# A change to a kernel

A Trainium2 kernel in raw Bass. Each change is traced through the code before it is run; then its result is given, and at the end why.

## The inputs

From the reference program:

~~~python
D_MODEL = 2048
BATCH = 1
SEQ = 256
DEPTH = 2
DEC_BATCH = 8
DEC_SEQ = 4
PAST_LEN = 2048
PAGE_SIZE = 128
MIX_WIDTH = D_MODEL
SWA_WIDTH = MIX_WIDTH // 2
RET_WIDTH = MIX_WIDTH - SWA_WIDTH
SWA_HEADS = 8
SWA_KV_HEADS = 2
SWA_HEAD_DIM = SWA_WIDTH // SWA_HEADS
WINDOW = 128
BLOCK = WINDOW
RET_HEADS = 4
RET_KEY_DIM = RET_WIDTH // RET_HEADS
RET_VAL_DIM = RET_WIDTH // RET_HEADS
RET_CHUNK = 128
ROPE_BASE = 10000.0
N_BUCKETS = 32
MAX_DISTANCE = 128
EPS = 1e-6
_FF_RAW = -(-8 * D_MODEL // 3)
D_FF = -(-_FF_RAW // 256) * 256
_SEG = (SWA_HEADS * SWA_HEAD_DIM, SWA_KV_HEADS * SWA_HEAD_DIM, SWA_KV_HEADS * SWA_HEAD_DIM,
        RET_HEADS * RET_KEY_DIM, RET_HEADS * RET_KEY_DIM, RET_HEADS * RET_VAL_DIM, RET_WIDTH)
IN_COLS = sum(_SEG)
SPLITS = tuple(int(s) for s in np.cumsum(_SEG)[:-1])
kernel_name = "hymba_swa_sink_retention_decode_step"
_drawn_inputs = setup_inputs
def setup_inputs(seed: int = 0) -> dict:
    key = jax.random.key(seed)
    ks = jax.random.split(key, 16)
    f32 = jnp.float32
    kv_shape = (DEPTH, DEC_BATCH, WINDOW, SWA_KV_HEADS, SWA_HEAD_DIM)
    return {
        "x_prompt": jax.random.normal(ks[0], (BATCH, SEQ, D_MODEL), f32),
        "x_sample": jax.random.normal(ks[1], (DEC_BATCH, DEC_SEQ, D_MODEL), f32),
        "cache_k_win": jax.random.normal(ks[2], kv_shape, f32),
        "cache_v_win": jax.random.normal(ks[3], kv_shape, f32),
        "state_ret": 0.5 * jax.random.normal(ks[4], (DEPTH, DEC_BATCH, RET_HEADS, RET_KEY_DIM, RET_VAL_DIM), f32),
        "rel_bias": 0.5 * jax.random.normal(ks[5], (N_BUCKETS, SWA_HEADS), f32),
        "w_in": jax.random.normal(ks[6], (DEPTH, D_MODEL, IN_COLS), f32) * D_MODEL ** -0.5,
        "sinks": 0.5 * jax.random.normal(ks[7], (DEPTH, SWA_HEADS), f32),
        "w_o": jax.random.normal(ks[8], (DEPTH, MIX_WIDTH, D_MODEL), f32) * MIX_WIDTH ** -0.5,
        "norm_mix": 1.0 + 0.05 * jax.random.normal(ks[9], (DEPTH, D_MODEL), f32),
        "norm_ffn": 1.0 + 0.05 * jax.random.normal(ks[10], (DEPTH, D_MODEL), f32),
        "w_gate_up": jax.random.normal(ks[11], (DEPTH, D_MODEL, 2 * D_FF), f32) * D_MODEL ** -0.5,
        "w_down": jax.random.normal(ks[12], (DEPTH, D_FF, D_MODEL), f32) * D_FF ** -0.5,
        "norm_final": 1.0 + 0.05 * jax.random.normal(ks[13], (D_MODEL,), f32),
    }
def setup_inputs(seed=0):
    import zlib
    import numpy as np
    out = dict(_drawn_inputs(seed))
    spreads = {}
    factors = {'sinks': 6.715}
    for name, (base, spread) in spreads.items():
        noise = np.random.default_rng([zlib.crc32(name.encode()), seed]).standard_normal(out[name].shape)
        drawn = base * np.exp(spread * noise) if base else spread * noise
        out[name] = __import__('jax').numpy.asarray(drawn.astype(out[name].dtype))
    for name, factor in factors.items():
        out[name] = (out[name] * factor).astype(out[name].dtype)
    return out
~~~

## The kernel

This version passes the check below. Parts that the changes do not touch are left out, as marked.

~~~python
from contextlib import ExitStack
import concourse.bass as bass
from concourse import mybir
F32 = mybir.dt.float32
F32R = mybir.dt.float32r
ACT = mybir.ActivationFunctionType
ALU = mybir.AluOpType
AX = mybir.AxisListType
P = 128
D_MODEL = 2048
DEPTH = 2
NP = 256
# ... lines 13 to 15 left out
T = NP + NS
KT = D_MODEL // P
D_FF = 5632
FT = D_FF // P
HEADS = 8
KV = 2
WIN = 128
RH = 4
# ... lines 24 to 28 left out
R_IN, R_O, R_FFN, R_DOWN = 0, 22, 30, 74
ROUNDS = 98
P_IN, P_O, P_FFN, P_DOWN = 0, 22, 30, 74
PAIRS_PER_ACC = 41
FULL = (4, 4, 4, 4)
DOWN_ROUNDS = (FULL, FULL, (4, 4, 2, 2))
CREDIT = 2
LEAD = 3
XLEN = 3 * P
# ... lines 38 to 44 left out
TABLE_COLS = _at
# ... lines 46 to 57 left out
def use_number(name, layer, group=0):
# ... lines 59 to 62 left out
    at = layer * (pre + RH * grp + post) + names.index(name)
    if part == "group":
        return at + group * grp + pre
    if part == "post":
        return at + pre + RH * grp
    return at
def hybrid_trunk(nc, xT, cache_k, cache_v, state, rel_bias, w_in, sinks, sinksT, w_o, gainsT, w_gate_up,
                 w_down, tables, onehot, yT, new_kp, new_vp, new_rp, new_ks, new_vs, new_rs):
    bias_rows = nc.dram_tensor("bias_rows", (HEADS, P, XLEN), F32)
    with ExitStack() as ctx:
        def sb(name, shape, dt=F32):
            return ctx.enter_context(nc.sbuf_tensor(name, shape, dt))
        def sem(name):
            return ctx.enter_context(nc.semaphore(name))
        x_res = sb("x_res", [P, KT, T])
        xg_hi = sb("xg_hi", [P, KT, T], F32R)
        xg_lo = sb("xg_lo", [P, KT, T], F32R)
# ... lines 80 to 82 left out
        cst = sb("cst", [P, TABLE_COLS])
        gains = sb("gains", [P, 2 * DEPTH + 1, KT])
        sink_p = sb("sink_p", [P, DEPTH, HEADS])
        sink_s = sb("sink_s", [64, DEPTH])
# ... lines 87 to 89 left out
        pair_tmp = sb("pair_tmp", [P, 2, T])
        kT = sb("kT", [P, KV, T])
# ... lines 92 to 95 left out
        cat_hi = sb("cat_hi", [P, KT, T], F32R)
        cat_lo = sb("cat_lo", [P, KT, T], F32R)
        scratch0 = nc.sbuf_base
        hid_hi = sb("hid_hi", [P, FT - KT, T], F32R)
        hid_lo = sb("hid_lo", [P, FT - KT, T], F32R)
        scratch_end = nc.sbuf_base
        at = [scratch0]
        def over(name, shape, dt=F32):
            size = 4
            for n in shape[1:]:
                size *= n
            t = nc.alloc_sbuf_tensor_at(name, shape, dt, offset=at[0])
            at[0] += (size + 31) // 32 * 32
            assert at[0] <= scratch_end, (name, at[0] - scratch_end)
            return t
        setup_hot = nc.alloc_sbuf_tensor_at("setup_hot", [33, XLEN + HEADS + DEPTH], F32, offset=scratch0)
        setup_rows = nc.alloc_sbuf_tensor_at("setup_rows", [HEADS, XLEN + DEPTH], F32, offset=scratch0 + 2048)
        qT = over("qT", [P, HEADS, T])
        biasT = over("biasT", [P, 2, NP])
        kc = over("kc", [P, 2, PAIR])
        vc = over("vc", [P, 2, PAIR])
        kcT = over("kcT", [P, 4, P])
# ... lines 118 to 123 left out
        q_rot = over("q_rot", [P, 2, T])
        vr = over("vr", [P, 2, T])
        rot_tmp = over("rot_tmp", [P, 2, T])
        gate = over("gate", [P, 2, T])
# ... lines 128 to 133 left out
        q_dec = over("q_dec", [P, 2, NS])
        q_head = over("q_head", [P, 2, NP])
        probs = [over(f"probs{h}", [P, NP + P]) for h in range(2)]
        pT = over("pT", [P, NP + P])
        stats = over("stats", [P, 24])
        st = over("st", [P, 2 * DB, PAIR])
        ps = ctx.enter_context(nc.psum_tensor("ps", [P, 8, 512], F32))
        acc = [ps[:, 0:2, 0:T], ps[:, 2:4, 0:T]]
        def bank(name, cols, parts=P, c0=0, p0=0):
            return ps[p0:p0 + parts, BANK_OF[name], c0:c0 + cols]
        def table(name, parts=P):
            a, b = TABLES[name]
            return cst[0:parts, a:b]
        ident, ones, eps, cos, sin = (table(n) for n in ("ident", "ones", "eps", "cos", "sin"))
# ... lines 148 to 159 stand in the diff
        x_new = sem("x_new")
        xg_hi_ready = sem("xg_hi_ready")
# ... lines 162 to 202 left out
        setup_done = sem("setup_done")
        setup_filled = sem("setup_filled")
        rows_ready = sem("rows_ready")
        rows_stored = sem("rows_stored")
        setup_loaded = sem("setup_loaded")
        bias_s_loaded = sem("bias_s_loaded")
# ... lines 209 to 214 stand in the diff
            e.wait_ge(bank_read[BANK_OF[name]], use_number(name, layer, group) + 1)
        def copied(e, name, layer, group=0):
            e.wait_ge(bank_read[BANK_OF[name]], use_number(name, layer, group) + 2)
        def steady(e):
            e.sem_inc(waited, 1)
# ... lines 220 to 231 stand in the diff
                for s in range(chunks):
                    j = 2 * s + 1
                    sp.wait_ge(split_ready[j % 4], 2 * r + j // 4 + 1)
                    src = view[:, bass.ds(layer, 1), kt:kt + sizes[s], bass.ds(col, PAIR)]
                    sp.dma_start(raw[s][:, 0:sizes[s], :],
                                 src.rearrange("p l t n -> p (l t) n")).then_inc(raw_loaded[s], 16)
                    kt += sizes[s]
            with sp.Fori(0, DEPTH) as layer:
# ... lines 240 to 242 left out
                with sp.Fori(0, 4) as i:
                    load_round(r0 + 2 + i, w_in, layer, i * PAIR)
                with sp.Fori(0, RH) as g:
                    for n, col in enumerate((IN_KR, IN_QR, IN_VR, IN_GR)):
                        load_round(r0 + 6 + g * 4 + n, w_in, layer, g * PAIR + col)
                with sp.Fori(0, 8) as i:
                    load_round(r0 + R_O + i, w_o, layer, i * PAIR)
                with sp.Fori(0, FT // 2) as i:
                    load_round(r0 + R_FFN + i * 2, w_gate_up, layer, i * PAIR)
                    load_round(r0 + R_FFN + i * 2 + 1, w_gate_up, layer, i * PAIR + D_FF)
                with sp.Fori(0, 8) as i:
                    for n, sizes in enumerate(DOWN_ROUNDS):
                        load_round(r0 + R_DOWN + i * 3 + n, w_down, layer, i * PAIR, 16 * n, sizes)
            load_round(DEPTH * ROUNDS, w_in, 0, 0, chunks=2)
        @block.scalar
        def _(act):
            def split(r, j0, j1, sizes=FULL):
                for j in range(j0, j1):
                    s, q, n = j // 2, j % 4, sizes[j // 2] // 2
                    act.wait_ge(raw_loaded[s], r * 16 + 16)
                    act.wait_ge(ring_used[q], 2 * r + j // 4 + 1)
                    nc.scalar.activation(w_hi[q][:, 0:n, :], raw[s][:, n * (j % 2):n * (j % 2) + n, :],
                                         ACT.Copy).then_inc(hi_ready[q], 1)
# ... lines 266 to 280 stand in the diff
                                     scale=1.0 / D_MODEL).then_inc(bank_read[BANK_OF[name]], 1)
            def copy_out(dst, name, cols, parts=P, c0=0, done=True):
                ins = nc.scalar.activation(dst, bank(name, cols, parts, c0), ACT.Copy)
# ... lines 284 to 298 stand in the diff
                rms("rms_mix", layer)
                split(r0 + 1, LEAD, 7)
# ... lines 301 to 304 left out
                act.drain().then_inc(tok_ready, 1)
# ... lines 306 to 313 left out
                act.drain().then_inc(tok_ready, 1)
# ... lines 315 to 317 left out
                split(r0 + 6, 0, LEAD)
                with act.Fori(0, RH) as g:
# ... lines 320 to 324 left out
                    for h in range(2):
                        nc.scalar.activation(q_head[:, h:h + 1, :], qT[:, bass.ds(g + 4 * h, 1), 0:NP], ACT.Copy)
                    for h in range(2):
                        src = qT[:, 4 * h:4 * h + 4, bass.ds(g * 2 * DT + NP, 2 * DT)]
                        ins = nc.scalar.activation(
                            samp_q[:, 32 * h:32 * h + 32].rearrange("p (b h t) -> p b h t", b=2, h=4),
                            src.rearrange("p h (b t) -> p b h t", b=2), ACT.Copy)
# ... lines 332 to 357 left out
                    nc.scalar.activation(stats[0:64, 23:24], stats[0:64, 21:22], ACT.Exp,
                                         bias=sink_s[:, bass.ds(layer, 1)]).then_inc(samp_exp, 1)
# ... lines 360 to 375 left out
                    ins.then_inc(bank_read[BANK_OF["kr_tok"]], 1)
# ... lines 377 to 409 left out
                    act.drain().then_inc(rp_ready, 1)
                    act.wait_ge(gate_raw, done + 1)
                    nc.scalar.activation(gate[:], gate[:], ACT.Silu).then_inc(gate_ready, 1)
                    filled(act, "gnorm", layer, g)
                    nc.scalar.activation(rot_tmp[:, 0, :], bank("gnorm", T), ACT.Sqrt, bias=eps,
                                         scale=1.0 / PAIR).then_inc(bank_read[BANK_OF["gnorm"]], 1)
                    act.wait_ge(mixed_ready, done + 1)
                    steady(act)
                    nc.scalar.activation(cat_hi[:, bass.ds(g * 2 + HEADS, 2), :], vr[:],
                                         ACT.Copy).then_inc(cat_hi_ready, 1)
# ... lines 420 to 430 left out
                def gate_up(i, t_hi, first=False):
                    r = r0 + R_FFN + i * 2
                    n = layer * (FT // 2) + i
                    if not first:
                        split_on(r)
                    split(r + 1, LEAD, 4)
                    act.wait_ge(ffn_gate, n + 1)
                    nc.scalar.activation(pair_tmp[:], pair_tmp[:], ACT.Silu).then_inc(ffn_silu, 1)
                    split(r + 1, 4, 8)
                    split(r + 2, 0, LEAD)
                    act.wait_ge(hid_ready32, n + 1)
                    steady(act)
                    nc.scalar.activation(t_hi, pair_tmp[:], ACT.Copy).then_inc(hid_hi_ready, 1)
                gate_up(0, cat_hi[:, 0:2, :], first=True)
                with act.Fori(1, KT // 2) as i:
                    gate_up(i, cat_hi[:, bass.ds(i * 2, 2), :])
                with act.Fori(0, (FT - KT) // 2) as i:
                    gate_up(i + KT // 2, hid_hi[:, bass.ds(i * 2, 2), :])
                with act.Fori(0, 4) as i:
                    for c in range(2):
                        r = r0 + R_DOWN + i * 6 + 3 * c
                        split(r, LEAD, 8)
                        split(r + 1, 0, 8)
                        split(r + 2, 0, 8, DOWN_ROUNDS[2])
                        split(r + 3, 0, LEAD)
                        n = layer * 16 + 8 + i * 2 + c
                        act.wait_ge(x_new, n + 1)
                        residual_pair(i * 4 + 2 * c, layer * 2 + 2, n + 8)
            rms("rms_mix", DEPTH)
            for i in range(4):
                act.wait_ge(y_ready, 4 * i + 4)
                act.dma_start(yT.rearrange("(t p) n -> p t n", p=P)[:, 4 * i:4 * i + 4, :],
                              x_res[:, 4 * i:4 * i + 4, :]).then_inc(out_stored, 16)
            act.wait_ge(out_stored, 64)
        @block.vector
        def _(dve):
            def split(r, j0, j1, sizes=FULL):
                for j in range(j0, j1):
                    s, q, n = j // 2, j % 4, sizes[j // 2] // 2
                    dve.wait_ge(hi_ready[q], 2 * r + j // 4 + 1)
                    nc.vector.tensor_tensor(w_lo[q][:, 0:n, :], raw[s][:, n * (j % 2):n * (j % 2) + n, :],
                                            w_hi[q][:, 0:n, :].bitcast(F32),
                                            ALU.subtract).then_inc(split_ready[q], 1)
# ... lines 474 to 481 stand in the diff
                    ins = nc.vector.scalar_tensor_tensor(
                        xg_lo[:, bass.ds(t + c, 1), :], x_res[:, bass.ds(t + c, 1), :],
                        gains[:, norm, bass.ds(t + c, 1)],
                        xg_hi[:, bass.ds(t + c, 1), :].bitcast(F32), ALU.mult, ALU.subtract)
                ins.then_inc(xg_ready, 1)
            def reciprocal_std(name, layer):
                copied(dve, name, layer)
                nc.vector.reciprocal(rstd[:], rstd[:])
# ... lines 490 to 524 stand in the diff
                            dve.wait_ge(group_loaded, done * 48 + 48)
                        s = stats[:, 12 * h:12 * h + 12]
# ... lines 527 to 529 left out
                        nc.vector.scalar_tensor_tensor(probs[h][:, P:P + NP], bank(f"s{h}", NP, P, P), SCALE,
                                                       biasT[:, h, :], ALU.mult,
                                                       ALU.add).then_inc(bank_read[BANK_OF[f"s{h}"]], 1)
                        dve.drain()
                        nc.vector.tensor_reduce(s[:, 0:1], probs[h][:, 0:P], AX.X, ALU.max)
                        nc.vector.tensor_reduce(s[:, 1:2], probs[h][:, P:P + NP], AX.X, ALU.max)
                        dve.drain()
                        nc.vector.tensor_scalar(s[:, 2:4], s[:, 0:2], s[:, 10:11], -1.0, ALU.max,
                                                ALU.mult).then_inc(negmax_ready, 1)
                    def normalise(h):
# ... lines 540 to 542 left out
                        dve.drain()
                        nc.vector.reciprocal(s[:, 0:2], s[:, 8:10])
                        dve.drain()
# ... lines 546 to 548 left out
                    def rotate(x):
                        dve.drain()
                        nc.vector.tensor_tensor(rot_tmp[:], x[:], over_pair(cos), ALU.mult)
                        nc.vector.tensor_tensor(pair_tmp[:], x[:], over_pair(sin), ALU.mult)
                        dve.drain()
                        nc.vector.tensor_tensor(x[:, 0, :], rot_tmp[:, 0, :], pair_tmp[:, 1, :], ALU.subtract)
                        return nc.vector.tensor_tensor(x[:, 1, :], pair_tmp[:, 0, :], rot_tmp[:, 1, :], ALU.add)
                    def head_lo(h):
                        dve.wait_ge(cat_hi_ready, done * 4 + h + 1)
                        nc.vector.tensor_tensor(cat_lo[:, bass.ds(g + 4 * h, 1), 0:NP], bank(f"pv{h}", NP).unsqueeze(1),
                                                cat_hi[:, bass.ds(g + 4 * h, 1), 0:NP].bitcast(F32),
                                                ALU.subtract).then_inc(bank_read[BANK_OF[f"pv{h}"]], 1)
                    split(r, 3, 7)
                    scores(0)
                    split(r, 7, 8)
                    split(r + 1, 0, 2)
# ... lines 565 to 571 stand in the diff
                    split(r + 1, 3, 5)
                    normalise(1)
                    filled(dve, "samp_s", layer, g)
                    nc.vector.scalar_tensor_tensor(samp_p[:], bank("samp_s", P + NS, 64), SCALE, bias_s[:],
                                                   ALU.mult, ALU.add).then_inc(bank_read[BANK_OF["samp_s"]], 1)
                    dve.drain()
                    nc.vector.tensor_tensor(samp_p[:, P:P + NS], samp_p[:, P:P + NS],
                                            table("own", 64)[:, bass.ds(g * NS, NS)], ALU.add)
                    dve.drain()
                    nc.vector.tensor_reduce(stats[0:64, 20:21], samp_p[:], AX.X, ALU.max)
                    dve.drain()
                    nc.vector.tensor_scalar(stats[0:64, 21:22], stats[0:64, 20:21],
                                            sink_s[:, bass.ds(layer, 1)], -1.0, ALU.max,
# ... lines 585 to 588 left out
                    dve.drain()
                    nc.vector.reciprocal(stats[0:64, 22:23], stats[0:64, 20:21])
                    dve.drain()
# ... lines 592 to 598 stand in the diff
                    nc.vector.tensor_tensor(
                        q_dec[:], q_rot[:, :, NP:T],
# ... lines 601 to 609 left out
                                            table("decay")[:, bass.ds(g * NP, P)], ALU.mult)
                    nc.vector.tensor_tensor(ret_sT[0:NS, NP + P:], bank("ret_s", NS, NS, NP + P),
# ... lines 612 to 618 stand in the diff
                        where = [x[:, 4 * h:4 * h + 4, bass.ds(g * 2 * DT + NP, 2 * DT)].rearrange(
                            "p h (b t) -> p b h t", b=2) for x in (cat_lo, cat_hi)]
# ... lines 621 to 623 left out
                    ins.then_inc(bank_read[BANK_OF["samp_pv"]], 1)
                    dve.sem_inc(group_used, 1)
# ... lines 626 to 629 left out
                                                ALU.mult).then_inc(own_ready, 1)
                    split(r + 4, 0, LEAD)
# ... lines 632 to 638 stand in the diff
                        filled(dve, f"st{b}", layer, g)
                        if b + 2 < DB:
                            own_keys(b + 2)
                        s = st[:, 2 * b:2 * b + 2, :]
                        nc.vector.scalar_tensor_tensor(
                            s, s, table("gammaC")[:, bass.ds(g, 1)],
                            bank(f"st{b}", 512).rearrange("p (k n) -> p k n", k=2), ALU.mult,
                            ALU.add).then_inc(bank_read[BANK_OF[f"st{b}"]], 1)
                    dve.drain().then_inc(st_updated, 1)
                    copied(dve, "gnorm", layer, g)
                    nc.vector.reciprocal(rot_tmp[:, 0, :], rot_tmp[:, 0, :])
                    dve.drain()
                    for v in range(2):
                        nc.vector.tensor_tensor(vr[:, v, :], bank(f"o{v}", T), rot_tmp[:, 0, :],
                                                ALU.mult).then_inc(bank_read[BANK_OF[f"o{v}"]], 1)
                    dve.drain()
                    dve.wait_ge(gate_ready, done + 1)
                    nc.vector.tensor_tensor(vr[:], vr[:], gate[:], ALU.mult).then_inc(mixed_ready, 1)
                    dve.wait_ge(cat_hi_ready, done * 4 + 4)
# ... lines 658 to 665 stand in the diff
                    lo_of_pair(i * 4 + 2 * c, norm, n)
# ... lines 667 to 673 stand in the diff
                def gate_up(i, t_hi, t_lo, first=False):
                    r = r0 + R_FFN + i * 2
# ... lines 676 to 689 stand in the diff
                    nc.vector.tensor_tensor(t_lo, pair_tmp[:], t_hi.bitcast(F32), ALU.subtract).then_inc(hid_ready, 1)
                gate_up(0, cat_hi[:, 0:2, :], cat_lo[:, 0:2, :], first=True)
                with dve.Fori(1, KT // 2) as i:
                    gate_up(i, cat_hi[:, bass.ds(i * 2, 2), :], cat_lo[:, bass.ds(i * 2, 2), :])
                with dve.Fori(0, (FT - KT) // 2) as i:
                    gate_up(i + KT // 2, hid_hi[:, bass.ds(i * 2, 2), :], hid_lo[:, bass.ds(i * 2, 2), :])
                with dve.Fori(0, 4) as i:
                    for c in range(2):
                        r = r0 + R_DOWN + i * 6 + 3 * c
                        split(r, LEAD, 8)
# ... lines 700 to 706 stand in the diff
                                               rstd[:], ALU.mult, ALU.mult).then_inc(y_ready, 1)
        @block.tensor
        def _(pe):
            def products(r, a, x_hi, x_lo, kt0=0, kt_x=0, j0=0, j1=8, sizes=FULL, kts=KT, ready=None):
                for j in range(j0, j1):
                    s, q, n = j // 2, j % 4, sizes[j // 2] // 2
                    k0 = kt0 + sum(sizes[0:s]) + n * (j % 2)
                    if ready is not None and j % 2 == 0:
                        ready(k0, sizes[s])
                    pe.wait_ge(split_ready[q], 2 * r + j // 4 + 1 + CREDIT)
                    for t in range(n):
                        k = k0 + t
                        x = k - kt0 + kt_x
                        for c in range(2):
                            cols = slice(P * c, P * c + P)
                            out = acc[a][:, c, :]
                            nc.tensor.matmul(out, w_hi[q][:, t, cols], x_hi[:, x, :], start=(k == 0),
                                             stop=False, skip_group_check=True)
                            nc.tensor.matmul(out, w_hi[q][:, t, cols], x_lo[:, x, :], start=False,
                                             stop=False, skip_group_check=True)
                            ins = nc.tensor.matmul(out, w_lo[q][:, t, cols], x_hi[:, x, :], start=False,
                                                   stop=(k == kts - 1), skip_group_check=True)
                    ins.then_inc(ring_used[q], 1)
            def acc_free(a, layer, pair):
                pe.wait_ge(acc_read[a], layer * PAIRS_PER_ACC + pair + 1)
# ... lines 732 to 736 left out
            for q in range(4):
                pe.sem_inc(ring_used[q], 1)
# ... lines 739 to 749 stand in the diff
                    def ready(k0, size):
                        pe.wait_ge(xg_ready, layer * 16 + (k0 + size) // 2)
# ... lines 752 to 764 stand in the diff
                    nc.tensor.transpose(bank("k_tok", P, P, P * kv), kT[:, kv, P:NP], ident)
                    ins = nc.tensor.transpose(bank("k_tok", P, NS, PAIR + P * kv), kT[:, kv, NP:T], ident)
                ins.then_inc(bank_filled[BANK_OF["k_tok"]], 1)
                in_pair(r0 + 1, 1, 0, 4, 8)
                in_pair(r0 + 2, 0, 1, 0, 4)
                pe.wait_ge(qkv_ready, layer * 6 + 2)
                free(pe, "v_tok", layer)
                for b in range(2):
                    for kv in range(KV):
                        ins = nc.tensor.transpose(bank("v_tok", P, P, PAIR * b + P * kv), vr[:, kv, P * b:P * b + P],
                                                  ident)
                ins.then_inc(bank_filled[BANK_OF["v_tok"]], 1)
                in_pair(r0 + 2, 0, 1, 4, 6)
                free(pe, "v_tok_s", layer)
                for kv in range(KV):
                    ins = nc.tensor.transpose(bank("v_tok_s", P, NS, P * kv), vr[:, kv, NP:T], ident)
                ins.then_inc(bank_filled[BANK_OF["v_tok_s"]], 1)
                in_pair(r0 + 2, 0, 1, 6, 8)
                for n in range(1, 4):
                    in_pair(r0 + 2 + n, n % 2, 1 + n // 2)
                with pe.Fori(0, RH) as g:
                    done = layer * RH + g
                    r = r0 + 6 + g * 4
                    pair = g * 2 + 3
# ... lines 789 to 792 left out
                    def scores(h):
                        fill(f"s{h}")
                        nc.tensor.matmul(bank(f"s{h}", P), q_head[:, h, 0:P], kT[:, h, 0:P], start=True, stop=True)
                        is_filled(nc.tensor.matmul(bank(f"s{h}", NP, P, P), q_head[:, h, P:NP], kT[:, h, 0:NP],
# ... lines 797 to 895 left out
                    for b in range(2):
                        for d in range(2):
                            ins = nc.tensor.transpose(bank("vr_tok", P, P, PAIR * b + P * d),
                                                      vr[:, d, P * b:P * b + P], ident)
                    is_filled(ins, "vr_tok")
                    fill("vr_tok_s")
                    for d in range(2):
                        ins = nc.tensor.transpose(bank("vr_tok_s", P, NS, P * d), vr[:, d, NP:T], ident)
                    is_filled(ins, "vr_tok_s")
                    in_pair(r + 3, 1, pair + 1, 4, 8)
# ... lines 906 to 943 left out
                with pe.Fori(0, 4) as i:
# ... lines 945 to 966 stand in the diff
                    for c in range(2):
                        acc_free(c, layer, i + P_DOWN // 2)
                        r = r0 + R_DOWN + i * 6 + 3 * c
# ... lines 970 to 976 stand in the diff
        @block.gpsimd
        def _(pool):
            st_tiles = st[:].rearrange("p (b k) v -> p b k v", b=DB)
            def add_squares(n):
                pool.wait_ge(sq_ready, n + 1)
                nc.gpsimd.tensor_tensor(sq_acc[:], sq_acc[:], pair_tmp[:, 0, :], ALU.add)
                pool.drain()
                nc.gpsimd.tensor_tensor(sq_acc[:], sq_acc[:], pair_tmp[:, 1, :], ALU.add)
                pool.drain().then_inc(sq_added, 1)
            pool.dma_start(setup_hot[:, 0:XLEN], onehot).then_inc(setup_loaded, 16)
            pool.dma_start(setup_hot[0:32, XLEN:XLEN + HEADS], rel_bias).then_inc(setup_loaded, 16)
            with nc.allow_non_contiguous_dma(reason="16 sinks"):
                pool.dma_start(setup_rows[:, XLEN:XLEN + DEPTH], sinksT).then_inc(setup_loaded, 16)
            pool.dma_start(sink_p[:], sinks.rearrange("(o l) h -> o l h", o=1).to_broadcast([P, DEPTH, HEADS])
                           ).then_inc(bias_s_loaded, 16)
            pool.sem_inc(sq_added, 1)
# ... lines 993 to 998 stand in the diff
                           ).then_inc(rows_stored, 16)
            pool.wait_ge(rows_stored, 16)
            def shifted(head, col, dims):
                return bass.AP(bias_rows, head * (P * XLEN) + (P - 1 + col), dims)
            for b in range(2):
                for h in range(HEADS):
                    row = (h // 4) * 32 + b * 16 + (h % 4) * DT
                    pool.dma_start(bias_s[row:row + DT, 0:P],
                                   shifted(h, 0, [[XLEN - 1, DT], [1, P]])).then_inc(bias_s_loaded, 16)
                    pool.dma_start(bias_s[row:row + DT, P:P + NS].rearrange("p (b t) -> p b t", b=DB),
                                   shifted(h, P, [[XLEN - 1, DT], [0, DB], [1, DT]])).then_inc(bias_s_loaded, 16)
            pool.wait_ge(bias_s_loaded, 16 + 2 * 2 * HEADS * 16)
# ... lines 1011 to 1018 stand in the diff
                steady(pool)
# ... lines 1020 to 1032 left out
                pool.sem_inc(tok_left, 1)
                with pool.Fori(0, RH) as g:
# ... lines 1035 to 1040 left out
                    pool.dma_start(biasT[:], shifted(g, 0, [[XLEN - 1, P], [4 * P * XLEN, 2], [1, NP]])
                                   ).then_inc(group_loaded, 16)
                    for dst, src in ((kc, cache_k), (vc, cache_v)):
                        pool.dma_start(dst[:], src[bass.ds(layer, 1), bass.ds(g * 2, 2)].rearrange(
# ... lines 1045 to 1054 left out
                    pool.sem_inc(rp_free, 1)
# ... lines 1056 to 1060 left out
                pool.sem_inc(mixer_left, 1)
                for part in range(2):
# ... lines 1063 to 1068 left out
                    pool.drain()
                    with pool.Fori(0, KT // 2) as i:
                        add_squares(layer * 16 + 8 * part + 8 + i)
def shape_tables():
    import numpy as np
    f = np.float32
    cst = np.zeros((P, TABLE_COLS), f)
# ... lines 1076 to 1114 left out
def kernel(x_prompt, x_sample, cache_k_win, cache_v_win, state_ret, rel_bias, w_in, sinks, w_o, norm_mix,
# ... lines 1116 to 1119 left out
    cst, hot = shape_tables()
    x = np.concatenate([np.asarray(x_prompt).reshape(NP, D_MODEL), np.asarray(x_sample).reshape(NS, D_MODEL)])
    gains = np.stack([g for l in range(DEPTH) for g in (np.asarray(norm_mix)[l], np.asarray(norm_ffn)[l])]
# ... lines 1123 to 1143 left out
~~~

## The check

Each version is built for the chip and then run in the instruction-level simulator with its race detector on. The run must end, and the outputs must be finite and agree with the reference within bounds. A version can fail by a data race, a semaphore race, a deadlock, NaN or inf, wrong values, a read of memory that it has not written, or a refusal by the build. The simulator fills memory that was never written with NaN and refuses most reads of bytes that still belong to an earlier tile. The race detector takes semaphore waits and drains, with what follows from them, as order. Queue order serves between TensorE's matmuls and transposes, except in the row-tile case below; on another engine it does not order a compute instruction's write after an earlier compute instruction's read, whatever the distance. It also counts as data races, when nothing orders them, two engines on one PSUM bank and 32-partition quadrant, reads included; two matmuls from different row tiles of one tiling mode into one bank and quadrant; and two Pool instructions in which different Q7 cores both read or both write the same 16 partitions, the cores being counted from each operand's start partition. A wait on an engine's compute instruction covers its earlier compute instructions. Most reads of SBUF or PSUM bytes last written under another tensor's name are refused, padding included.

## Change 1, to the kernel above

~~~diff
--- before.py
+++ after.py
@@ -148,12 +148,12 @@
         def over_pair(ap):
             return ap.unsqueeze(1).to_broadcast([P, 2, ap.shape[1]])
         consts_loaded = sem("consts_loaded")
-        x_loaded = [sem(f"x_loaded{i}") for i in range(2)]
+        gains_loaded = sem("gains_loaded")
+        x_loaded = [sem(f"x_loaded{i}") for i in range(4)]
         raw_loaded = [sem(f"raw_loaded{s}") for s in range(4)]
         hi_ready = [sem(f"hi_ready{q}") for q in range(4)]
         split_ready = [sem(f"split_ready{q}") for q in range(4)]
         ring_used = [sem(f"ring_used{q}") for q in range(4)]
-        acc_full = [sem(f"acc_full{a}") for a in range(2)]
         acc_read = [sem(f"acc_read{a}") for a in range(2)]
         bank_filled = {b: sem(f"bank_filled{b}") for b in range(4, 8)}
         bank_read = {b: sem(f"bank_read{b}") for b in range(4, 8)}
@@ -209,6 +209,8 @@
         y_ready = sem("y_ready")
         out_stored = sem("out_stored")
         waited = sem("waited")
+        def multiplied(e, r):
+            e.wait_ge(ring_used[3], 2 * r + 3)
         def filled(e, name, layer, group=0):
             e.wait_ge(bank_filled[BANK_OF[name]], use_number(name, layer, group) + 1)
         def free(e, name, layer, group=0):
@@ -220,12 +222,10 @@
         block = ctx.enter_context(nc.Block())
         @block.sync
         def _(sp):
-            sp.dma_start(cst[:], tables).then_inc(consts_loaded, 16)
-            sp.dma_start(gains[:], gainsT).then_inc(consts_loaded, 16)
-            for i in range(2):
-                h = KT // 2
-                sp.dma_start(x_res[:, h * i:h * i + h, :],
-                             xT.rearrange("(t p) n -> p t n", p=P)[:, h * i:h * i + h, :]).then_inc(x_loaded[i], 16)
+            sp.dma_start(gains[:], gainsT).then_inc(gains_loaded, 16)
+            for i in range(4):
+                sp.dma_start(x_res[:, 4 * i:4 * i + 4, :],
+                             xT.rearrange("(t p) n -> p t n", p=P)[:, 4 * i:4 * i + 4, :]).then_inc(x_loaded[i], 16)
             def load_round(r, w, layer, col, kt0=0, sizes=FULL, chunks=4):
                 view = w.rearrange("l (t p) n -> p l t n", p=P)
                 kt = kt0
@@ -266,15 +266,19 @@
             def split_on(r):
                 split(r, LEAD, 8)
                 split(r + 1, 0, LEAD)
-            def residual_pair(t, norm, n):
+            def pair_hi(t, norm):
                 steady(act)
                 for c in range(2):
                     ins = nc.scalar.activation(xg_hi[:, bass.ds(t + c, 1), :], x_res[:, bass.ds(t + c, 1), :],
                                                ACT.Copy, scale=gains[:, norm, bass.ds(t + c, 1)])
                 ins.then_inc(xg_hi_ready, 1)
+            def pair_squares(t, n):
                 act.wait_ge(sq_added, n + 1)
                 steady(act)
                 nc.scalar.activation(pair_tmp[:], x_res[:, bass.ds(t, 2), :], ACT.Square).then_inc(sq_ready, 1)
+            def residual_pair(t, norm, n):
+                pair_hi(t, norm)
+                pair_squares(t, n)
             def rms(name, layer):
                 filled(act, name, layer)
                 nc.scalar.activation(rstd[:], bank(name, T), ACT.Sqrt, bias=eps,
@@ -284,15 +288,21 @@
                 if done:
                     ins.then_inc(bank_read[BANK_OF[name]], 1)
                 return ins
-            act.wait_ge(consts_loaded, 32)
+            act.dma_start(cst[:], tables).then_inc(consts_loaded, 16)
+            act.wait_ge(gains_loaded, 16)
+            for i in range(4):
+                act.wait_ge(x_loaded[i], 16)
+                pair_hi(4 * i, 0)
+                pair_hi(4 * i + 2, 0)
+                if i < LEAD:
+                    split(0, i, i + 1)
+            with act.Fori(0, KT // 2) as i:
+                pair_squares(i * 2, i)
+            act.wait_ge(consts_loaded, 16)
             act.wait_ge(setup_filled, 1)
-            nc.scalar.activation(setup_rows[:, 0:XLEN], ps[0:HEADS, 4, 0:XLEN], ACT.Copy).then_inc(rows_ready, 1)
-            nc.scalar.activation(sink_s[:], ps[0:64, 5, 0:DEPTH], ACT.Copy).then_inc(setup_done, 1)
-            act.wait_ge(x_loaded[0], 16)
-            act.wait_ge(x_loaded[1], 16)
-            with act.Fori(0, KT // 2) as i:
-                residual_pair(i * 2, 0, i)
-            split(0, 0, LEAD)
+            nc.scalar.activation(setup_rows[:, 0:XLEN], ps[0:HEADS, 4, 0:XLEN], ACT.Copy).then_inc(bank_read[4], 1)
+            nc.scalar.activation(sink_s[:], ps[0:64, 5, 0:DEPTH], ACT.Copy).then_inc(bank_read[5], 1)
+            act.drain().then_inc(rows_ready, 1)
             with act.Fori(0, DEPTH) as layer:
                 r0 = layer * ROUNDS
                 split_on(r0)
@@ -474,8 +484,6 @@
             def split_on(r):
                 split(r, LEAD, 8)
                 split(r + 1, 0, LEAD)
-            def acc_wait(a, layer, pair):
-                dve.wait_ge(acc_full[a], layer * PAIRS_PER_ACC + pair + 1)
             def lo_of_pair(t, norm, n):
                 dve.wait_ge(xg_hi_ready, n + 1)
                 for c in range(2):
@@ -490,35 +498,38 @@
                 dve.drain()
             for q in range(4):
                 dve.sem_inc(split_ready[q], CREDIT)
-                dve.sem_inc(bank_read[4 + q], 1)
             for a in range(2):
                 dve.sem_inc(acc_read[a], 1)
+            for b in (6, 7):
+                dve.sem_inc(bank_read[b], 1)
             dve.sem_inc(group_used, 1)
-            dve.wait_ge(consts_loaded, 32)
             nc.vector.memset(setup_hot[32:33, XLEN:XLEN + HEADS], 1.0).then_inc(setup_done, 1)
-            with dve.Fori(0, KT // 2) as i:
-                lo_of_pair(i * 2, 0, i)
-            split(0, 0, LEAD)
+            dve.wait_ge(gains_loaded, 16)
+            for i in range(4):
+                lo_of_pair(4 * i, 0, 2 * i)
+                lo_of_pair(4 * i + 2, 0, 2 * i + 1)
+                if i < LEAD:
+                    split(0, i, i + 1)
+            dve.wait_ge(consts_loaded, 16)
             with dve.Fori(0, DEPTH) as layer:
                 r0 = layer * ROUNDS
                 split_on(r0)
                 reciprocal_std("rms_mix", layer)
-                def evacuate(dst, a, n):
-                    acc_wait(a, layer, n)
+                def evacuate(dst, a, r):
+                    multiplied(dve, r)
                     return nc.vector.tensor_tensor(dst, acc[a], over_pair(rstd[:]), ALU.mult)
-                evacuate(kT[:], 0, 0).then_inc(acc_read[0], 1)
+                evacuate(kT[:], 0, r0).then_inc(acc_read[0], 1)
                 dve.drain().then_inc(qkv_ready, 1)
                 split_on(r0 + 1)
-                evacuate(vr[:], 1, 0).then_inc(acc_read[1], 1)
+                evacuate(vr[:], 1, r0 + 1).then_inc(acc_read[1], 1)
                 dve.drain().then_inc(qkv_ready, 1)
                 for n in range(4):
                     split_on(r0 + 2 + n)
-                    evacuate(qT[:, 2 * n:2 * n + 2, :], n % 2, 1 + n // 2).then_inc(acc_read[n % 2], 1)
+                    evacuate(qT[:, 2 * n:2 * n + 2, :], n % 2, r0 + 2 + n).then_inc(acc_read[n % 2], 1)
                     dve.drain().then_inc(qkv_ready, 1)
                 with dve.Fori(0, RH) as g:
                     done = layer * RH + g
                     r = r0 + 6 + g * 4
-                    pair = g * 2 + 3
                     def scores(h):
                         filled(dve, f"s{h}", layer, g)
                         if h == 0:
@@ -565,7 +576,7 @@
                     scores(1)
                     normalise(0)
                     split(r + 1, 2, 3)
-                    acc_wait(0, layer, pair)
+                    multiplied(dve, r)
                     nc.vector.scalar_tensor_tensor(k_rot[:], acc[0], KSCALE, over_pair(rstd[:]), ALU.mult,
                                                    ALU.mult).then_inc(acc_read[0], 1)
                     rotate(k_rot).then_inc(kr_ready, 1)
@@ -592,7 +603,7 @@
                     nc.vector.tensor_scalar(samp_p[:], samp_p[:], stats[0:64, 22:23], None,
                                             ALU.mult).then_inc(samp_probs, 1)
                     split(r + 2, 0, 3)
-                    evacuate(q_rot[:], 1, pair).then_inc(acc_read[1], 1)
+                    evacuate(q_rot[:], 1, r + 1).then_inc(acc_read[1], 1)
                     head_lo(0)
                     rotate(q_rot)
                     dve.drain()
@@ -612,7 +623,7 @@
                                             table("decay_s", NS)[:, bass.ds(g * NS, NS)],
                                             ALU.mult).then_inc(bank_read[BANK_OF["ret_s"]], 1)
                     split(r + 3, 1, 3)
-                    evacuate(vr[:], 0, pair + 1).then_inc(acc_read[0], 1)
+                    evacuate(vr[:], 0, r + 2).then_inc(acc_read[0], 1)
                     dve.drain().then_inc(vr_ready, 1)
                     dve.wait_ge(cat_hi_ready, done * 4 + 3)
                     for h in range(2):
@@ -632,7 +643,7 @@
                     copied(dve, "kr_tok_s", layer, g)
                     own_keys(0)
                     own_keys(1)
-                    evacuate(gate[:], 1, pair + 1).then_inc(acc_read[1], 1)
+                    evacuate(gate[:], 1, r + 3).then_inc(acc_read[1], 1)
                     dve.drain().then_inc(gate_raw, 1)
                     dve.wait_ge(state_loaded, done * 32 + 32)
                     for b in range(DB):
@@ -658,8 +669,8 @@
                     nc.vector.tensor_tensor(cat_lo[:, bass.ds(g * 2 + HEADS, 2), :], vr[:],
                                             cat_hi[:, bass.ds(g * 2 + HEADS, 2), :].bitcast(F32),
                                             ALU.subtract).then_inc(cat_ready, 1)
-                def add_to_residual(a, pair, i, c, n, norm):
-                    acc_wait(a, layer, pair)
+                def add_to_residual(a, r, i, c, n, norm):
+                    multiplied(dve, r)
                     xs = x_res[:, bass.ds(i * 4 + 2 * c, 2), :]
                     nc.vector.tensor_tensor(xs, acc[a], xs, ALU.add).then_inc(acc_read[a], 1)
                     dve.drain().then_inc(x_new, 1)
@@ -667,7 +678,7 @@
                 with dve.Fori(0, 4) as i:
                     for c in range(2):
                         split_on(r0 + R_O + i * 2 + c)
-                        add_to_residual(c, i + P_O // 2, i, c, layer * 16 + i * 2 + c + 8, layer * 2 + 1)
+                        add_to_residual(c, r0 + R_O + i * 2 + c, i, c, layer * 16 + i * 2 + c + 8, layer * 2 + 1)
                 split(r0 + R_FFN, LEAD, 8)
                 split(r0 + R_FFN + 1, 0, LEAD)
                 reciprocal_std("rms_ffn", layer)
@@ -676,14 +687,14 @@
                     n = layer * (FT // 2) + i
                     if not first:
                         split_on(r)
-                    evacuate(pair_tmp[:], 0, i + P_FFN // 2).then_inc(acc_read[0], 1)
+                    evacuate(pair_tmp[:], 0, r).then_inc(acc_read[0], 1)
                     dve.drain().then_inc(ffn_gate, 1)
                     split(r + 1, 3, 6)
                     dve.wait_ge(ffn_silu, n + 1)
                     nc.vector.tensor_tensor(pair_tmp[:], pair_tmp[:], over_pair(rstd[:]), ALU.mult)
                     split(r + 1, 6, 8)
                     split(r + 2, 0, 3)
-                    acc_wait(1, layer, i + P_FFN // 2)
+                    multiplied(dve, r + 1)
                     nc.vector.tensor_tensor(pair_tmp[:], acc[1], pair_tmp[:], ALU.mult).then_inc(acc_read[1], 1)
                     dve.drain().then_inc(hid_ready32, 1)
                     dve.wait_ge(hid_hi_ready, n + 1)
@@ -700,7 +711,7 @@
                         split(r + 1, 0, 8)
                         split(r + 2, 0, 8, DOWN_ROUNDS[2])
                         split(r + 3, 0, LEAD)
-                        add_to_residual(c, i + P_DOWN // 2, i, c, layer * 16 + 8 + i * 2 + c + 8, layer * 2 + 2)
+                        add_to_residual(c, r + 2, i, c, layer * 16 + 8 + i * 2 + c + 8, layer * 2 + 2)
             reciprocal_std("rms_mix", DEPTH)
             for t in range(KT):
                 nc.vector.scalar_tensor_tensor(x_res[:, t, :], x_res[:, t, :], gains[:, 2 * DEPTH, t:t + 1],
@@ -739,11 +750,11 @@
             pe.sem_inc(down_done, 1)
             pe.wait_ge(setup_done, 1)
             pe.wait_ge(setup_loaded, 48)
+            pe.wait_ge(consts_loaded, 16)
             nc.tensor.matmul(ps[0:HEADS, 4, 0:XLEN], setup_hot[:, XLEN:XLEN + HEADS], setup_hot[:, 0:XLEN],
                              start=True, stop=True)
             nc.tensor.matmul(ps[0:64, 5, 0:DEPTH], table("head_rows", HEADS), setup_rows[:, XLEN:XLEN + DEPTH],
                              start=True, stop=True).then_inc(setup_filled, 1)
-            pe.wait_ge(setup_done, 2)
             with pe.Fori(0, DEPTH) as layer:
                 r0 = layer * ROUNDS
                 def in_pair(r, a, n, j0=0, j1=8, first=False):
@@ -752,13 +763,11 @@
                     if j0 == 0:
                         acc_free(a, layer, n)
                     products(r, a, xg_hi, xg_lo, j0=j0, j1=j1, ready=ready if first else None)
-                    if j1 == 8:
-                        pe.drain().then_inc(acc_full[a], 1)
-                in_pair(r0, 0, 0, 0, 4, first=True)
-                in_pair(r0, 0, 0, 4, 8, first=True)
+                in_pair(r0, 0, 0, first=True)
+                in_pair(r0 + 1, 1, 0, 0, 2)
                 pe.wait_ge(sq_added, layer * 16 + 8 + 1)
                 sum_partitions("rms_mix", layer, [sq_acc[:]])
-                in_pair(r0 + 1, 1, 0, 0, 4)
+                in_pair(r0 + 1, 1, 0, 2, 4)
                 pe.wait_ge(qkv_ready, layer * 6 + 1)
                 free(pe, "k_tok", layer)
                 for kv in range(KV):
@@ -945,22 +954,19 @@
                     for c in range(2):
                         acc_free(c, layer, i + P_O // 2)
                         products(r0 + R_O + i * 2 + c, c, cat_hi, cat_lo)
-                        pe.drain().then_inc(acc_full[c], 1)
                 def ffn_ready(k0, size):
                     pe.wait_ge(xg_ready, layer * 16 + 8 + (k0 + size) // 2)
                 acc_free(0, layer, P_FFN // 2)
                 products(r0 + R_FFN, 0, xg_hi, xg_lo, ready=ffn_ready)
-                pe.drain().then_inc(acc_full[0], 1)
+                acc_free(1, layer, P_FFN // 2)
+                products(r0 + R_FFN + 1, 1, xg_hi, xg_lo, j1=2)
                 pe.wait_ge(sq_added, layer * 16 + 16 + 1)
                 sum_partitions("rms_ffn", layer, [sq_acc[:]])
-                acc_free(1, layer, P_FFN // 2)
-                products(r0 + R_FFN + 1, 1, xg_hi, xg_lo)
-                pe.drain().then_inc(acc_full[1], 1)
+                products(r0 + R_FFN + 1, 1, xg_hi, xg_lo, j0=2)
                 with pe.Fori(1, FT // 2) as i:
                     for c in range(2):
                         acc_free(c, layer, i + P_FFN // 2)
                         products(r0 + R_FFN + i * 2 + c, c, xg_hi, xg_lo)
-                        pe.drain().then_inc(acc_full[c], 1)
                 def hid_wait(k0, size):
                     pe.wait_ge(hid_ready, layer * (FT // 2) + (k0 + size) // 2)
                 with pe.Fori(0, 4) as i:
@@ -970,7 +976,6 @@
                         products(r, c, cat_hi, cat_lo, kts=FT, ready=hid_wait)
                         products(r + 1, c, hid_hi, hid_lo, 16, 0, kts=FT, ready=hid_wait)
                         products(r + 2, c, hid_hi, hid_lo, 32, 16, sizes=DOWN_ROUNDS[2], kts=FT, ready=hid_wait)
-                        pe.drain().then_inc(acc_full[c], 1)
                 pe.sem_inc(down_done, 1)
             pe.wait_ge(sq_added, DEPTH * 16 + 8 + 1)
             sum_partitions("rms_mix", DEPTH, [sq_acc[:]])
@@ -993,6 +998,8 @@
             pool.sem_inc(rp_free, 1)
             nc.gpsimd.memset(sq_acc[:], 0.0)
             pool.drain()
+            with pool.Fori(0, KT // 2) as i:
+                add_squares(i)
             pool.wait_ge(rows_ready, 1)
             pool.dma_start(bass.AP(bias_rows, 0, [[P * XLEN, HEADS], [XLEN, P], [1, XLEN]]),
                            setup_rows[:, 0:XLEN].unsqueeze(1).to_broadcast([HEADS, P, XLEN])
@@ -1011,8 +1018,6 @@
             for w_new, w_old in ((new_ks, cache_k), (new_vs, cache_v)):
                 pool.dma_start(w_new[:, :, 0:WIN - DT].rearrange("l b w k d -> (l b) (w k d)"),
                                w_old[:, :, DT:WIN].rearrange("l b w k d -> (l b) (w k d)")).then_inc(state_stored, 16)
-            with pool.Fori(0, KT // 2) as i:
-                add_squares(i)
             with pool.Fori(0, DEPTH) as layer:
                 pool.wait_ge(down_done, layer + 1)
                 pool.wait_ge(tok_ready, layer * 2 + 1)
~~~

### Trace

1. The diff in order.
- Semaphores: `gains_loaded` is added, `x_loaded` grows from two to four, `acc_full` goes.
- `multiplied(e, r)` waits `ring_used[3]` for `2 * r + 3`.
- SP loads gains and four x quarters; `cst` moves to the ACT queue.
- ACT: `residual_pair` splits into `pair_hi` and `pair_squares`. The setup copies move behind the squares; their increments become `bank_read[4]` and `bank_read[5]`, and `rows_ready` rides a drain.
- DVE: `bank_read` credits only for banks 6 and 7; `consts_loaded` waits move; every `acc_wait` becomes `multiplied`.
- PE: drains and `setup_done` 2 go, `consts_loaded` comes, and the partition sums move after two chunks of the next round.
- Pool: the eight `add_squares` move ahead of `rows_ready`, the `bias_rows` store and the `bias_s` loads.

2. Does `ring_used[3] >= 2r+3` mean that round r is finished? PE first adds 1. Each round increments queue 3 at j=3 and j=7. After round 0 the value is 3, after round 1 it is 5, after round 195 it is 393, and the formula gives 3, 5, 393. The short round (4,4,2,2) still runs j=0..7. The increment sits on the last matmul of j=7, and matmuls complete in program order, so acc is complete. The call sites pass r0, r0+1, r0+2+n, r, r+1, r+2, r+3, r0+R_O+i*2+c for the output projection, and r+2 for down, each the last round of its accumulation.

3. Can DVE reading acc meet PE in a bank? acc[0] is banks 0 and 1, acc[1] banks 2 and 3. PE returns to an accumulator only through `acc_free` on `acc_read`. For FFN, P_FFN//2 = 15 asks for layer*41+16: 3 input pairs, 8 group pairs, 4 output pairs and the first credit make 16. The removed drains leave no open pair there.

4. Startup of x. ACT waits `gains_loaded` and `x_loaded[i]`, and issues two pairs per i, raising `xg_hi_ready` to 2i+2. DVE asks n=2i and 2i+1, so 2i+1 and 2i+2; at i=3 that is 7 and 8. Splits j=0,1,2 occur at i=0,1,2 on both engines and use raw[0], raw[0], raw[1], already requested by SP. Ring credit 1 suffices. PE asks `xg_ready` up to 8, and eight increments arrive.

5. Squares: is there a cycle with Pool? `pair_squares(0, 0)` wants `sq_added` 1, given early by Pool. `add_squares(0)` wants `sq_ready` 1. The middle trip i=4 wants 5, and the last i=7 wants 8 and leaves 9, which PE waits for. Pool now does this before it waits `rows_ready`, and ACT raises `rows_ready` after the squares, so they do not wait on each other.

6. Setup banks. PE waits `setup_done` 1, `setup_loaded` 48 and `consts_loaded`, then writes banks 4 and 5. ACT waits `setup_filled`, copies both, and gives each bank its first `bank_read` credit. The printed `free` calls ask for use number plus 1, so a later fill waits for the copy. Every bank still starts from one credit, and no increment precedes the data it stands for. The bodies of `fill` and `sum_partitions` are left out.

7. Moved partition sums. `in_pair(r0 + 1, 1, 0, 0, 2)` needs splits j=0,1 of r0+1. ACT runs `split_on(r0)`, which covers r0+1 j=0..2, before `rms`; DVE does so before `reciprocal_std`. No cycle. For FFN, DVE splits R_FFN+1 j=0..2 before its reciprocal; ACT's matching lines are left out, so that side cannot be closed from the page. Printed `gate_up(0, ..., first=True)` starts at `split(r + 1, LEAD, 4)`, so the early chunks come before it.

8. Constants and gains: `cst` has waits on ACT, DVE and PE before use; gains have waits on ACT and DVE. All close.

9. What did the old place of `add_squares` order? Formerly Pool waited `rows_stored`, then `bias_s_loaded`, and only then raised `sq_added` to 9. PE's wait for 9, then `rms_mix`, ACT, and DVE's reciprocal therefore came after the store of `setup_rows` and the loads of `bias_s`. That edge is now gone.

10. First user: `bias_s` and `sink_p`. In the group loop DVE has `dve.wait_ge(group_loaded, done * 48 + 48)`, on DMAs that Pool issues after `pool.wait_ge(bias_s_loaded, ...)`. This still orders the samp_s read of `bias_s`.

11. Second user: the bytes of `setup_rows`. It is at scratch0+2048, 8 partitions, 386*4 = 1544 bytes, so 2048..3592. `qT` is the first `over` tensor, at scratch0, 8*288*4 = 9216 bytes. `qT[:, 0:2, :]` covers 0..2304 and `qT[:, 2:4, :]` covers 2304..4608. Both overlap the 1536 bytes per partition that Pool's `bias_rows` DMA reads.

12. What orders that read before the qT writes? Pool's chain is `rows_ready`, DMA, `rows_stored`, bias loads, their wait, the cache copies, then `down_done` and `tok_ready`. The printed lines show no increment by Pool after the store and before the layer loop that another engine waits for. DVE reaches qT by `split_on(r0 + 2)`, then `multiplied(dve, r0 + 2)`. PE for rounds r0 to r0+2 prints waits on `xg_ready`, `split_ready`, `acc_read`, `sq_added` 9, `qkv_ready` and bank frees. `sq_added` 9 now precedes the store.

13. Could the hidden ACT lines around `tok_ready` carry it? Pool raises `tok_left` only after its layer 0 token stores, and its printed start gives no credit. A layer 0 wait before r0+2 ends would need Pool's token phase to be over, while the second `tok_ready` depends on v_tok_s within r0+2. The lines are left out, but no printed edge exists. ACT's write of `setup_rows` is ordered with DVE; the DMA's read is not. In time the DMA probably ends earlier, but that is not order, and the Trainium skill's DMA page gives the completion semaphore as the ordering available.

14. Weighing. The accumulator counts, startup and setup banks hold. The hidden ACT order before `rms_ffn` is a small deadlock risk, met later. The earliest and strongest fault is the unordered pair: Pool's DMA reading `setup_rows` against DVE's `evacuate(qT[:, 0:2, :], 0, r0 + 2)` over the same bytes. The forecast is a data race reported in layer 0.

Verdict before the run: it fails with a data race (chance of passing: 22 in 100).

### Result

The version failed with a data race.

~~~text
RaceCondition: Single-core race (core 0)
WRITE(qT_51) without proper synchronization with prior op READ(setup_rows_50) that updates rows_stored to 16, but this WRITE only waited on rows_stored >= 0. The prior op is SDMA packets on SWDGE queue 0 (qPoolDynamic) engines 0,1,2,3,4,5,6,7 (#4 on engine 0).
Prior Instruction I-6699 :  PL DMACopy wait:S[rows_ready]>=1 out=[dt.float32@bias_rows_set:[[384, 1024], [1, 1], [1, 384]]] in=[dt.float32@setup_rows_50_set:[[386, 8], [0, 128], [1, 384]]] queue=qPoolDynamic mode=Copy oob_is_err=True cce_op=AluOpType.bypass single_packet=False ant_dge_precooked=False  update:S[rows_stored]+=16
Current Instruction I-2317 : DVE TensorTensor wait:S[ring_used3]>=R[DVE_tmp_2314] out=[dt.float32@qT_51_set:[[2304, 128], [1, 576]]] in=[dt.float32@ps_set:[[4096, 128], [512, 2], [1, 288]], dt.float32@rstd_set:[[288, 128], [0, 2], [1, 288]]] op=AluOpType.mult  update:S[acc_read0]++1
~~~

## Trying a fix

Steps 11 and 12 found this fault: I-6699 is Pool's `bias_rows` store reading `setup_rows`, and I-2317 is DVE's `evacuate` into `qT[:, 0:2, :]`, which waits only on `ring_used[3]`. DVE needs `rows_stored` 16 before its first `qT` write.

~~~diff
--- before.py
+++ after.py
@@ -524,4 +524,5 @@
                 evacuate(vr[:], 1, r0 + 1).then_inc(acc_read[1], 1)
                 dve.drain().then_inc(qkv_ready, 1)
+                dve.wait_ge(rows_stored, 16)
                 for n in range(4):
                     split_on(r0 + 2 + n)
~~~

The full 16 means the store has finished reading, and both overlapping `qT` pairs follow the wait. Only this DMA raises `rows_stored`, so layer 1 passes at 16 too. Pool needs `rows_ready`, which ACT raises before its layer loop, so no cycle arises. `bias_s` stays behind `group_loaded`. The remaining risk is a second fault, most likely in the left-out ACT lines before `rms_ffn`; it weighs little. Chance of passing: 87 in 100.

The patched version passed the check.

The patched version passed; it was not run on a chip. The pass confirms that a DVE wait on `rows_stored` closes the reported pair and brings no deadlock in the check. It cures the fault and keeps the whole change. It orders slightly more than the fault needs: the wait stands before `split_on(r0 + 2)`, so those splits, which touch no `qT` byte, also wait for the store in layer 0. A place between that split and the first `qT` write would hold less.

## Why change 1 failed

The deciding rule, from the DMA page of the Trainium skill, is that a DMA's completion semaphore is the ordering available. Before the change an incidental chain supplied it: Pool waited for the store, then ran the eight `add_squares`, and PE's wait for `sq_added` 9 passed that order through `rms_mix` to DVE. Without such an order a chip could store overwritten rows (not run).

The trace in hindsight. The trace's forecast was right. Steps 9, 11 and 12 decided it: the lost edge, the byte overlap, and no other printed edge to the `qT` write. The recounts agree: 1544 and 9216 bytes, ring values 3, 5 and 393, `sq_added` 9, and 16 for the FFN accumulator.

Step 13's claims about `tok_left` and the second `tok_ready` rested on left-out lines; the message settles that no hidden edge ordered this pair. Step 7's ACT side before `rms_ffn` was also unseen. The patched version leaves those lines alone and passes, so that deadlock doubt does not show in the simulator.

To carry over. When work that raises a semaphore moves ahead of a DMA wait on the same queue, list what later engines learned through that semaphore, and check by bytes whether a tensor placed over the DMA's source or destination was protected only by it.
